# A change to a kernel

A Trainium2 kernel in Tile for eight cores. Each change is traced through the code before it is run; then its result is given, and at the end why.

## The inputs

From the reference program:

~~~python
D_MODEL = 1024
BATCH = 1
SEQ = 512
DEPTH = 1
GRID_W = 64
CTX_LEN = 256
N_HEADS = 4
D_KEY = D_MODEL // 2
D_VAL = D_MODEL
HEAD_K = D_KEY // N_HEADS
HEAD_V = D_VAL // N_HEADS
DECAY_RANK = 16
DECAY_TAU = 16.0
CHUNK = 64
D_CONV = D_MODEL
CONV_W = 3
D_FF = ((-(-8 * D_MODEL // 3)) + 255) // 256 * 256
EPS = 1e-6
IN_SPLITS = (D_KEY, D_KEY, D_VAL, D_VAL, 2 * DECAY_RANK, D_CONV, D_CONV, D_CONV, D_MODEL, D_MODEL)
N_IN = sum(IN_SPLITS)
kernel_name = "hybrid_gla_shortconv_dit_block"
_drawn_inputs = setup_float32
def setup_float32(seed: int = 0) -> dict:
    key = jax.random.key(0)
    ks = jax.random.split(key, 20)
    nrm = lambda k, shape, s: jax.random.normal(k, shape, jnp.float32) * s
    return {
        "x": nrm(ks[0], (BATCH, SEQ, D_MODEL), 1.0),
        "c": nrm(ks[1], (BATCH, D_MODEL), 1.0),
        "ctx": nrm(ks[2], (BATCH, CTX_LEN, D_MODEL), 1.0),
        "c_ctx": nrm(ks[3], (D_MODEL,), 1.0),
        "w_ada": nrm(ks[4], (DEPTH, D_MODEL, 6 * D_MODEL), 0.5 * D_MODEL ** -0.5),
        "b_ada": nrm(ks[5], (DEPTH, 6 * D_MODEL), 0.01),
        "g_mix": 1.0 + nrm(ks[6], (DEPTH, D_MODEL), 0.02),
        "w_in": nrm(ks[7], (DEPTH, D_MODEL, N_IN), D_MODEL ** -0.5),
        "w_dec_up": nrm(ks[8], (DEPTH, 2, DECAY_RANK, D_KEY), DECAY_RANK ** -0.5),
        "b_dec": nrm(ks[9], (DEPTH, 2, D_KEY), 0.1),
        "g_head": 1.0 + nrm(ks[10], (DEPTH, HEAD_V), 0.02),
        "w_gla_out": nrm(ks[11], (DEPTH, D_VAL, D_MODEL), D_VAL ** -0.5),
        "w_conv": nrm(ks[12], (DEPTH, CONV_W, D_CONV), CONV_W ** -0.5),
        "w_conv_out": nrm(ks[13], (DEPTH, D_CONV, D_MODEL), D_CONV ** -0.5),
        "w_mix_out": nrm(ks[14], (DEPTH, D_MODEL, D_MODEL), D_MODEL ** -0.5),
        "g_ffn": 1.0 + nrm(ks[15], (DEPTH, D_MODEL), 0.02),
        "w_ffn_in": nrm(ks[16], (DEPTH, D_MODEL, 2 * D_FF), D_MODEL ** -0.5),
        "w_ffn_out": nrm(ks[17], (DEPTH, D_FF, D_MODEL), D_FF ** -0.5),
        "g_final": 1.0 + nrm(ks[18], (D_MODEL,), 0.02),
    }
def setup_float32(seed=0):
    import zlib
    import numpy as np
    out = dict(_drawn_inputs(seed))
    spreads = {}
    factors = {'ctx': 14.554,
     'c_ctx': 22.611,
     'b_ada': 4.45,
     'g_mix': 6.622,
     'w_dec_up': 3.214,
     'b_dec': 64.0,
     'g_head': 176.717,
     'g_ffn': 64.0,
     'g_final': 23.818}
    for name, (base, spread) in spreads.items():
        noise = np.random.default_rng([zlib.crc32(name.encode()), seed]).standard_normal(out[name].shape)
        drawn = base * np.exp(spread * noise) if base else spread * noise
        out[name] = __import__('jax').numpy.asarray(drawn.astype(out[name].dtype))
    for name, factor in factors.items():
        out[name] = (out[name] * factor).astype(out[name].dtype)
    return out
def setup_inputs():
    return {k: jnp.asarray(v).astype(jnp.bfloat16) for k, v in setup_float32(0).items()}
~~~

## The kernel

This version passes the check below. Lines that stand in the diff are not repeated here, as marked.

~~~python
from contextlib import ExitStack
from concourse import mybir
import concourse.bass as bass
ACT = mybir.ActivationFunctionType
ALU = mybir.AluOpType
ENG = mybir.EngineType
BF = mybir.dt.bfloat16
F32 = mybir.dt.float32
U16 = mybir.dt.uint16
EPS = 1e-6
CORES = ("core_a", "core_b", "hbm")
HEAD = ("core_a", "core_b")
def input_shard_spec():
    return {
        "w_dec_up": (None, None, None, HEAD),
        "b_dec": (None, None, HEAD),
        "g_head": (None, "hbm"),
        "w_conv": (None, None, CORES),
        "w_gla_out": (None, None, CORES),
        "w_conv_out": (None, None, CORES),
        "w_mix_out": (None, None, CORES),
        "w_ffn_out": (None, CORES, None),
        "g_final": (("core_b", "hbm"),),
    }
def kernel(tc, ins, outs):
    nc = tc.nc
    out = outs[0]
    V, A, P, TE, SP = nc.vector, nc.scalar, nc.gpsimd, nc.tensor, nc.sync
    pid = SP.partition_id()
    pid_v = V.partition_id()
    with ExitStack() as es:
        sb = es.enter_context(tc.sbuf_pool(name="sb", bufs=1))
        ps = es.enter_context(tc.psum_pool(name="ps", bufs=1))
        TAGS = {"ot": "xs", "w1s": "xn", "pt": "hT", "on0": "wada1", "on1": "xc",
                "fa00": "ek0", "fa01": "eq0", "fa02": "ek1", "fa10": "eq1", "fa11": "wc", "fa12": "ekk1",
                "ccs": "ek0", "t1": "eq0", "u": "ek1", "uc": "eq1", "tga": "ekk1", "tgb": "ekk2", "gs": "sp",
                "chs": "wc", "u0": "wc", "rB0": "Sall0", "rB1": "Sall1"}
        def T(name, shape, dt=BF):
            return sb.tile(shape, dt, name=name, tag=TAGS.get(name, name))
        def PSUM(tag, n):
            def mk(name, shape=(128, 512), dt=F32):
                return ps.tile(list(shape), dt, name=name, tag=tag, bufs=n)
            return mk
        PA, PB, PC = PSUM("A", 4), PSUM("B", 2), PSUM("C", 2)
        mod1g = T("mod1g", [128, 8, 4], F32)
        mod2g = T("mod2g", [128, 8, 4], F32)
        convg = T("convg", [128, 8, 512])
        ogg = [T(f"ogg{i}", [128, 8, 256]) for i in range(2)]
        ssg = [T(f"ssg{i}", [128, 8, 2], F32) for i in range(2)]
        mgg = [T(f"mgg{i}", [128, 8, 256]) for i in range(2)]
        x1g = [T(f"x1g{i}", [128, 8, 256]) for i in range(2)]
        s1g = [T(f"s1g{i}", [128, 8, 2], F32) for i in range(2)]
        fssg = [T(f"fssg{i}", [128, 8, 1], F32) for i in range(2)]
        pg, fing = ogg, mgg
        shared = [mod1g, mod2g, convg, *ogg, *ssg, *mgg, *x1g, *s1g, *fssg]
        cc = es.enter_context(
            tc.collective(replica_groups=[list(range(8))], shared_outs=[t[:] for t in shared], sems=len(shared) + 4)
        )
        sems = iter(cc.sems)
        es.enter_context(tc.manual_schedule(engines={ENG.PE, ENG.Activation, ENG.DVE, ENG.Pool, ENG.SP}))
        def gather(dst, src, pat="R p f -> S p R f", kind="repeat"):
            sem = next(sems)
            inc = cc.remote_dma_broadcast_einops(dst[:], src, remote_sem=sem, **{kind: pat})
            cc.wait_inc(sem, inc, acquire=[dst[:]])
        def ld(t, ap, eng=SP):
            eng.dma_start(out=t, in_=ap)
        nhalf = T("nhalf", [128, 8], F32)
        P.memset(nhalf[:], -0.5)
        def rpow(o, i, eps, n):
            t = T("rp_" + str(len(rp_n)), [128, 8], F32)
            rp_n.append(0)
            P.tensor_scalar(t[:, 0:n], i, eps, None, ALU.add)
            P.tensor_tensor(o, t[:, 0:n], nhalf[:, 0:n], ALU.pow)
        rp_n = []
        par1 = T("par1", [16, 128])
        par2 = T("par2", [128, 128])
        wada1 = T("wada1", [128, 8, 256])
        xs = T("xs", [128, 4, 1024])
# ... lines 79 to 89 stand in the diff
        ld(par2[0:8, :], ins["g_mix"][0, :].rearrange("(k p) -> k p", p=128), A)
        ld(par2[8:56, :], ins["b_ada"][0, :].rearrange("(k p) -> k p", p=128), A)
        ident = T("ident", [128, 128])
        ones = T("ones", [128, 128])
        masks = T("masks", [128, 2, 64])
        inc = [T(f"inc{d}", [128, 2, 64]) for d in range(2)]
        Md = [T(f"Md{d}", [128, 2, 64]) for d in range(2)]
        Mu = [T(f"Mu{d}", [128, 128]) for d in range(2)]
        V.memset(ident[:], 0.0)
        V.memset(wup32[:], 0.0)
        V.memset(ones[:], 1.0)
        V.memset(masks[:], 1.0)
        for d in range(2):
            V.memset(inc[d][:], 0.0)
            for hf in range(2):
                V.memset(inc[d][64 * hf:64 * hf + 64, hf, :], 1.0)
            V.memset(Mu[d][:], 1.0)
        P.affine_select(out=ident[:], in_=ident[:], pattern=[[-1, 128]], compare_op=ALU.not_equal,
                        fill=1.0, base=0, channel_multiplier=1)
        for d in range(2):
            pt_, cm_ = (1, -1) if d == 0 else (-1, 1)
            for hf in range(2):
                sl = slice(64 * hf, 64 * hf + 64)
                P.affine_select(out=inc[d][sl, hf, :], in_=inc[d][sl, hf, :], pattern=[[pt_, 64]],
                                compare_op=ALU.is_ge, fill=0.0, base=0, channel_multiplier=cm_)
                P.affine_select(out=masks[sl, d, :], in_=masks[sl, d, :], pattern=[[pt_, 64]],
                                compare_op=ALU.is_ge, fill=0.0, base=0, channel_multiplier=cm_)
            P.affine_select(out=Mu[d][:], in_=Mu[d][:], pattern=[[-pt_, 128]], compare_op=ALU.is_gt, fill=0.0,
                            base=0, channel_multiplier=-cm_)
        rep = T("rep", [32, 4, 32])
        V.tensor_copy(rep[:], ident[0:32, 0:32].unsqueeze(1).to_broadcast([32, 4, 32]))
        for d in range(2):
            V.tensor_copy(Md[d][:], inc[d][:])
            for hf in range(2):
                sub = slice(64 * hf + 32 * d, 64 * hf + 32 * d + 32)
                V.tensor_scalar(Md[d][sub, hf, :], Md[d][sub, hf, :], -1.0, None, ALU.add)
                V.memset(Md[d][sub, hf, 31 + d:32 + d], 1.0)
        for d in range(2):
            ld(wup32[16 * d:16 * d + 16, 128 * d:128 * d + 128], ins["w_dec_up"][0, d, :, :])
        ld(par2[56:64, :], ins["g_ffn"][0, :].rearrange("(k p) -> k p", p=128))
        ld(par2[64:65, :], ins["g_head"][:, :])
        ld(par2[65:68, :], ins["w_conv"][0, :, :])
        ld(bd[:], ins["b_dec"][:, :, :].rearrange("o d k -> o (d k)"))
        cp = PC("cp", [128, 16], BF)
        TE.transpose(cp[:], par1[:], ident[0:16, 0:16])
        cth = T("cth", [128, 16], F32)
        cs = T("cs", [128, 2, 8])
# ... lines 137 to 143 stand in the diff
                TE.matmul(m1p[:, t, :], lhsT=wada1[:, k, t * 128:(t + 1) * 128], rhs=cs[:, :, k], start=(k == 0), stop=(k == 7))
# ... lines 145 to 150 stand in the diff
        ld(w_dd[:], w_in[0, :, 3072:3104].rearrange("(k p) n -> p k n", p=128))
        def win(t, start, n=128):
            ld(t, w_in[0, :, bass.ds(start, n)].rearrange("(k p) n -> p k n", p=128))
            return t
        hd = (pid // 2) * 128
        w_kv = T("w_kv", [128, 8, 256])
        win(w_kv[:, :, 0:128], hd + 512)
        w_q = T("w_q", [128, 8, 128])
        win(w_q[:], hd)
        win(w_kv[:, :, 128:256], pid * 128 + 1024)
        ws = {}
        for name, c0 in (("g", 2048), ("cc", 4128), ("ch", 5152), ("cb", 3104), ("ga", 6176), ("gb", 7200)):
            ws[name] = T("w_" + name, [128, 8, 128])
            win(ws[name][:], pid * 128 + c0)
            if name == "cb":
                wada2 = T("wada2", [128, 8, 512])
                ld(wada2[:], ins["w_ada"][0, :, bass.ds(pid * 512 + 2048, 512)].rearrange("(k p) n -> p k n", p=128))
        xown = T("xown", [128, 4, 128])
        ld(xown[:], ins["x"][0, :, bass.ds(pid * 128, 128)].rearrange("(t p) n -> p t n", p=128))
        wo = {}
        for name in ("w_conv_out", "w_gla_out", "w_mix_out"):
            wo[name] = T("s_" + name, [128, 8, 128])
            ld(wo[name][:], ins[name][0, :, :].rearrange("(k p) n -> p k n", p=128))
        w1 = T("w1", [128, 8, 2, 352])
        for half in range(2):
            ld(w1[:, :, half, :], ins["w_ffn_in"][0, :, bass.ds(pid * 352 + 2816 * half, 352)].rearrange("(k p) n -> p k n", p=128))
        w2 = T("w2", [128, 3, 1024])
        ld(w2[:, 0:2, :], ins["w_ffn_out"][0, 0:256, :].rearrange("(k p) n -> p k n", p=128))
# ... lines 179 to 233 stand in the diff
        V.tensor_tensor(Am[:], m1v[:, 8:16, :], b1p[:].unsqueeze(2).to_broadcast([128, 8, 2]), ALU.add)
        V.tensor_tensor(Am[:], Am[:], col("gmix", 0, 8).unsqueeze(2).to_broadcast([128, 8, 2]), ALU.mult)
        V.tensor_tensor(Bm[:], m1v[:, 0:8, :], col("bada", 0, 8).unsqueeze(2).to_broadcast([128, 8, 2]), ALU.add)
        hT = T("hT", [128, 8, 512])
# ... lines 238 to 244 stand in the diff
        def proj(pt, w, rhs, ks=range(8)):
            for k in ks:
# ... lines 247 to 253 stand in the diff
        bdr = bd[:].unsqueeze(1).to_broadcast([1, 2, 256])
        def zp_mm(j, mk):
            zp = mk(f"zp{j}", [128, 2, 256])
            TE.matmul(zp[:], lhsT=ones[0:1, :], rhs=bdr, start=True, stop=False)
            for t in range(2):
                tok = (2 * j + t) * 128
                TE.matmul(zp[:, t, :], lhsT=dds[:, tok:tok + 128], rhs=wup[:], start=False, stop=(t == 1))
            A.activation(sp[:, 2 * j:2 * j + 2, :, :].rearrange("p t d k -> p (t d k)"), zp[:].rearrange("p t n -> p (t n)"),
                         ACT.Softplus, scale=-1.0)
        I16 = 1.0 / 16.0
# ... lines 264 to 297 stand in the diff
        ctp = PC("ctp", [128, 2, 2, 128])
        for d in range(2):
            for t in range(2):
                more = t == d
                TE.matmul(ctp[:, d, t, :], lhsT=sp[:, t, d, :], rhs=Mu[d][:], start=True, stop=not more)
                if more:
                    TE.matmul(ctp[:, d, t, :], lhsT=sp[:, 1 - t, d, :], rhs=ones[:], start=False, stop=True)
        ek = [T(f"ek{d}", [128, 512], F32) for d in range(2)]
        eq = [T(f"eq{d}", [128, 512], F32) for d in range(2)]
        emid = [T(f"emid{d}", [128, 8], F32) for d in range(2)]
        edec = [T(f"edec{d}", [128, 8], F32) for d in range(2)]
        ke = [T(f"ke{d}", [128, 8, 64]) for d in range(2)]
        kk = [T(f"kk{d}", [128, 8, 64]) for d in range(2)]
        qe = [T(f"qe{d}", [128, 8, 64]) for d in range(2)]
        qi = [T(f"qi{d}", [128, 8, 64]) for d in range(2)]
        wc = T("wc", [128, 2, 256], F32)
        kkc = T("kkc", [128, 2, 256])
        vs = T("vs", [128, 6, 128])
        sT = T("sT", [128, 2, 4, 128])
        P.memset(sT[:], 0.0)
        kkT = T("kkT", [128, 2, 6, 128])
        def flat(t):
            return t[:].rearrange("p n c -> p (n c)")
        def v_proj(p, h, n):
# ... lines 322 to 331 stand in the diff
        vcp = kvc[:, 256:512].rearrange("p (t n) -> p t n", t=2)
        v_proj(vcp, hc, 2)
        lo, hi = slice(0, 32), slice(32, 64)
        scp = []
        for d in range(2):
            eqv = eq[d][:].rearrange("p (n c) -> p n c", c=64)
            ekv = ek[d][:].rearrange("p (n c) -> p n c", c=64)
            mc, oc = (31, 63) if d == 0 else (32, 0)
            A.activation(eq[d][:], flat(dfp[d]), ACT.Exp, scale=-I16)
            A.activation(ek[d][:], flat(dfp[d]), ACT.Exp, scale=I16)
            V.tensor_copy(emid[d][:], eqv[:, :, mc])
            V.tensor_tensor(edec[d][:], eqv[:, :, mc], eqv[:, :, oc], ALU.mult)
            V.memset(eqv[:, :, mc:mc + 1], 1.0)
# ... lines 345 to 354 stand in the diff
            P.tensor_tensor(qi[d][:], qe[d][:], emid[d][:].unsqueeze(2).to_broadcast([128, 8, 64]), ALU.mult)
        for d in range(2):
            sc = PC(f"scp{d}", [128, 4, 2, 64])
            qa, qb = (hi, lo) if d == 0 else (lo, hi)
            o0 = 32 * d
            for pr in range(4):
                TE.matmul(sc[:, pr, :, qa], lhsT=ke[d][:, 2 * pr:2 * pr + 2, :].rearrange("p a b -> p (a b)"), rhs=qe[d][:, 2 * pr:2 * pr + 2, qa],
                          start=True, stop=True)
                for hf in range(2):
                    n, b = 2 * pr + hf, 64 * hf
# ... lines 365 to 371 stand in the diff
                TE.transpose(kt[:, 2 + t, :], kk[d][:, 2 * t:2 * t + 2, :].rearrange("p n c -> p (n c)"), ident[:])
            if d == 0:
                A.copy(kkT[:, d, :, :], kt[:])
# ... lines 375 to 386 stand in the diff
        for d in range(2):
# ... lines 388 to 401 stand in the diff
        proj(chp, ws["ch"], hT)
        def state(step):
            for d in range(2):
                n = step if d == 0 else 7 - step
                V.scalar_tensor_tensor(Sall[d][:, step + 1, :], Sall[d][:, step, :], edec[d][:, n:n + 1], kvt[(d, step)], ALU.mult, ALU.add)
        def select(d):
            qa, qb = (hi, lo) if d == 0 else (lo, hi)
            o0 = 32 * d
            for hf in range(2):
                b = 64 * hf
                for rows, q in ((slice(b, b + 64), qa), (slice(b + o0, b + o0 + 32), qb)):
                    nr = rows.stop - rows.start
                    V.copy_predicated(sT[rows, d, :, b + q.start:b + q.stop], masks[rows, d, q].unsqueeze(1).to_broadcast([nr, 4, 32]).bitcast(U16),
                                      scp[d][rows, :, hf, q])
        select(0)
        select(1)
        for step in range(4):
            state(step)
        for d in range(2):
            A.copy(Sb[d][:, 0:4, :], Sall[d][:, 0:4, :])
        for step in range(4, 7):
            state(step)
        A.activation(sg[:], gp[:], ACT.Silu)
        for d in range(2):
            A.copy(Sb[d][:, 4:8, :], Sall[d][:, 4:8, :])
        gh16 = T("gh16", [128, 1], F32)
        V.tensor_scalar(gh16[:], col("ghead"), 16.0, None, ALU.mult)
# ... lines 429 to 434 stand in the diff
            for j in range(2):
                pr = 2 * h2 + j
                for d in range(2):
                    TE.matmul(op[:, 2 * j:2 * j + 2, :], lhsT=vs[:, 2 + pr, :], rhs=sT[:, d, pr, :], start=(j == 0 and d == 0), stop=False)
            for n in range(4 * h2, 4 * h2 + 4):
                i = n - 4 * h2
                for d in range(2):
                    TE.matmul(op[:, i, :], lhsT=Sb[d][:, n if d == 0 else 7 - n, :], rhs=qi[d][:, n, :], start=False, stop=(i == 3 and d == 1))
            opf = flat(op)
            osq = T(f"osq{h2}", [128, 256])
            A.activation(osq[:], opf, ACT.Square)
            V.scalar_tensor_tensor(og[h2][:], opf, gh16[:], sg[:, h2 * 256:(h2 + 1) * 256], ALU.mult, ALU.mult)
            gather(ogg[h2], og[h2][:])
            ssp = PB(f"ssp{h2}", [128, 2])
            for t in range(2):
                TE.matmul(ssp[:, t:t + 1], lhsT=osq[:, t * 128:(t + 1) * 128], rhs=ones[:, 0:1], start=True, stop=True)
# ... lines 451 to 485 stand in the diff
        rhs_ = {}
        def rpre(i):
            hs = T(f"hs{i}", [128, 4, 2], F32)
            rh = T(f"rh{i}", [128, 4, 2])
            sv = ssg[i][:].rearrange("p (h v) t -> p h v t", v=2)
            V.tensor_tensor(hs[:], sv[:, :, 0, :], sv[:, :, 1, :], ALU.add)
            for hh in range(2):
                hv = slice(2 * hh, 2 * hh + 2)
                P.tensor_tensor(rh[:, hv, :], hs[:, hv, :], nhalf[:, 0:4].rearrange("p (a b) -> p a b", a=2), ALU.pow)
            rhs_[i] = rh
        def rnorm(i):
            rh = rhs_[i]
            rB = T(f"rB{i}", [128, 4, 256])
            on = T(f"on{i}", [128, 8, 256])
            for hh in range(2):
                rp = PB(f"rp{i}{hh}", [128, 2, 2, 128])
                for j in range(2):
                    for t in range(2):
                        TE.matmul(rp[:, j, t, :], lhsT=rh[:, 2 * hh + j, t:t + 1].to_broadcast([128, 128]), rhs=ident[:], start=True, stop=True)
                A.copy(rB[:, 2 * hh:2 * hh + 2, :], rp[:].rearrange("p j t n -> p j (t n)"))
                for h in range(2 * hh, 2 * hh + 2):
                    V.tensor_tensor(on[:, 2 * h:2 * h + 2, :], ogg[i][:, 2 * h:2 * h + 2, :],
                                    rB[:, h, :].unsqueeze(1).to_broadcast([128, 2, 256]), ALU.mult)
            return on
        def gla_out(i, on):
            sl = slice(256 * i, 256 * i + 256)
            ygp = PA(f"ygp{i}", [128, 256])
            proj(ygp, wo["w_gla_out"], on)
            mg = T(f"mg{i}", [128, 256], F32)
            V.scalar_tensor_tensor(mg[:], tg["ga"][:, sl], 1.0, ygp[:], ALU.add, ALU.mult)
            V.tensor_tensor(mgb[i][:], mg[:], t1[:, sl], ALU.add)
            gather(mgg[i], mgb[i][:])
        MT = [(0, 128), (128, 256), (256, 352)]
        w1s = T("w1s", [128, 8, 2, 352])
        gs = T("gs", [128, 2, 512])
        def scale_w1(ks):
            for k in ks:
                V.tensor_scalar(w1s[:, k, :, :], w1[:, k, :, :], A2[:, k:k + 1], None, ALU.mult)
        def scale_w2(ms):
# ... lines 525 to 534 stand in the diff
        gla_out(0, on0)
        on1 = rnorm(1)
        gla_out(1, on1)
        m2 = T("m2", [128, 32], F32)
        V.tensor_tensor(m2[:], mod2g[:].rearrange("p r t -> p (r t)"), col("bada", 16, 32), ALU.add)
        gt1 = T("gt1", [128, 1], F32)
        V.tensor_scalar(gt1[:], m2[:, bass.ds(pid_v, 1)], 0.5, None, ALU.mult)
        sh2b = T("sh2b", [128, 8])
        V.tensor_copy(sh2b[:], m2[:, 8:16])
        gt2b = T("gt2b", [128, 8])
# ... lines 545 to 556 stand in the diff
            mxp = PA(f"mxp{i}", [128, 256])
            proj(mxp, wo["w_mix_out"], mgg[i])
            x1 = T(f"x1_{i}", [128, 256])
            V.scalar_tensor_tensor(x1[:], mxp[:], gt1[:], xoT[:, sl], ALU.mult, ALU.add)
            gather(x1g[i], x1[:])
            xq = T(f"xq{i}", [128, 256])
            A.activation(xq[:], x1[:], ACT.Square)
            s1p = PC(f"s1p{i}", [128, 2])
            for t in range(2):
                TE.matmul(s1p[:, t:t + 1], lhsT=xq[:, t * 128:(t + 1) * 128], rhs=ones[:, 0:1], start=True, stop=True)
# ... lines 567 to 584 stand in the diff
            s1 = T(f"s1_{i}", [128, 2], F32)
            V.tensor_reduce(s1[:], s1g[i][:].rearrange("p r t -> p t r"), axis=mybir.AxisListType.X, op=ALU.add)
            rr = T(f"rr{i}", [128, 2], F32)
            P.tensor_tensor(rr[:], s1[:], nhalf[:, 0:2], ALU.pow)
            r1p = PC(f"r1p{i}", [128, 2, 128])
            for t in range(2):
                TE.matmul(r1p[:, t, :], lhsT=rr[:, t:t + 1].to_broadcast([128, 128]), rhs=identf[:], start=True, stop=True)
            r1 = T(f"r1_{i}", [128, 256], F32)
            A.copy(r1[:], flat(r1p))
            r1s[i] = r1
            x1o[i] = T(f"x1o{i}", [128, 2, 128])
            V.tensor_copy(x1o[i][:], x1g[i][:, bass.ds((pid_v % 4) * 2, 2), bass.ds((pid_v // 4) * 128, 128)])
        def ffn1(i, m):
            sl = slice(256 * i, 256 * i + 256)
            a, b = MT[m]
            n = b - a
            fp = PA(f"fp{i}{m}", [128, 2, 256])
            for half in range(2):
                for k in range(8):
                    TE.matmul(fp[0:n, half, :], lhsT=w1s[:, k, half, a:b], rhs=x1g[i][:, k, :], start=(k == 0), stop=(k == 7))
            if m == 0 and i == 0:
                ffn_norm(0)
                ffn_norm(1)
            fa = T(f"fa{i}{m}", [128, 2, 256], F32)
            V.tensor_tensor(fa[0:n], fp[0:n], r1s[i][0:n, :].unsqueeze(1).to_broadcast([n, 2, 256]), ALU.mult)
            fs = T(f"fs{i}{m}", [128, 256])
            A.activation(fs[0:n], fa[0:n, 0, :], ACT.Silu, bias=bf[0:n, 0, m:m + 1])
            V.scalar_tensor_tensor(f[0:n, m, sl], fa[0:n, 1, :], bf[0:n, 1, m:m + 1], fs[0:n], ALU.add, ALU.mult)
        pt = T("pt", [128, 2, 8, 256])
        def ffn2(i):
            for t in range(2):
                tok = 256 * i + 128 * t
                for ch in range(2):
                    pp2 = PA(f"pp{i}{t}{ch}")
                    for m, (a, b) in enumerate(MT):
                        n = b - a
                        TE.matmul(pp2[:], lhsT=f[0:n, m, tok:tok + 128], rhs=w2[0:n, m, ch * 512:(ch + 1) * 512], start=(m == 0), stop=(m == 2))
                    dst = pt[:, i, 4 * t + 2 * ch:4 * t + 2 * ch + 2, :].rearrange("p a b -> p (a b)")
                    if ch == 0:
                        A.copy(dst, pp2[:])
                    else:
                        V.tensor_copy(dst, pp2[:])
            gather(pg[i], pt[:, i, :, :], pat="R p S f -> S p R f", kind="rearrange")
        def total(i):
            xf = PB(f"xf{i}", [128, 256])
            for j in range(2):
                TE.matmul(xf[:, j * 128:(j + 1) * 128], lhsT=x1o[i][:, j, :], rhs=ident[:], start=(j == 0), stop=False)
            for s in range(8):
# ... lines 633 to 642 stand in the diff
            V.tensor_reduce(fs2[:], fssg[i][:].rearrange("p (t c) o -> p t (c o)", c=4), axis=mybir.AxisListType.X, op=ALU.add)
            rf = T(f"rf{i}", [128, 2], F32)
            rpow(rf[:], fs2[:], 1024.0 * EPS, 2)
# ... lines 646 to 655 stand in the diff
        ffn1(1, 2)
        total(0)
        ffn2(1)
        final(0)
        total(1)
        final(1)
~~~

## The check

Each version is built for the chip and then run in the instruction-level simulator with its race detector on. The run must end, and the outputs must be finite and agree with the reference within bounds. A version can fail by a data race, a semaphore race, a deadlock, NaN or inf, wrong values, a read of memory that it has not written, or a refusal by the build. The simulator fills memory that was never written with NaN and refuses most reads of bytes that still belong to an earlier tile. Tile gives a tile its slot at its first write; tiles of one tag take their slots in the order in which the code first writes them, while other ready work may be reordered; a deadlock over slots is found when the kernel is built.

## Change 1, to the kernel above

~~~diff
--- before.py
+++ after.py
@@ -79,11 +79,11 @@
         xc = T("xc", [128, 2, 1024])
         wup32 = T("wup32", [32, 256])
         bd = T("bd", [1, 256])
-        ld(wada1[:], ins["w_ada"][0, :, bass.ds(pid * 256, 256)].rearrange("(k p) n -> p k n", p=128))
         ld(par1[0:8, :], ins["c"][0, :].rearrange("(k p) -> k p", p=128), A)
         ld(par1[8:16, :], ins["c_ctx"][:].rearrange("(k p) -> k p", p=128), A)
         for tt in range(4):
             ld(xs[:, tt, :], ins["x"][0, tt * 128:(tt + 1) * 128, :])
+        ld(wada1[:], ins["w_ada"][0, :, bass.ds(pid * 256, 256)].rearrange("(k p) n -> p k n", p=128))
         ld(xc[:], ins["ctx"][0, :, :].rearrange("(t p) n -> p t n", p=128))
         PROW = {"gmix": 0, "bada": 8, "gffn": 56, "ghead": 64, "wconv": 65}
         NPAR = 68
@@ -137,7 +137,49 @@
         A.activation(cth[:], cp[:], ACT.Tanh, scale=0.5)
         V.scalar_tensor_tensor(cs[:].rearrange("p a b -> p (a b)"), cth[:], 1.0, cp[:], ALU.add, ALU.mult)
         warm = T("warm", [128, 1], F32)
-        A.activation(warm[:], ones[:, 0:1], ACT.Softplus)
+        junk = T("junk", [128, 256])
+        ssx = T("ssx", [128, 6], F32)
+        rx = T("rx", [128, 6], F32)
+        xn = T("xn", [128, 6, 1024])
+        xtp = [PA(f"xtp{j}", [128, 2, 512], BF) for j in range(4)]
+        xcp = []
+        def srct(i):
+            return xs[:, i, :] if i < 4 else xc[:, i - 4, :]
+        def stat(i):
+            if i in (0, 1, 3, 5):
+                A.activation(xn[:, i, :], srct(i), ACT.Square, accum_out=ssx[:, i:i + 1])
+            else:
+                V.scalar_tensor_tensor(xn[:, i, :], srct(i), 1.0, srct(i), ALU.mult, ALU.mult, accum_out=ssx[:, i:i + 1])
+            rpow(rx[:, i:i + 1], ssx[:, i:i + 1], 1024.0 * EPS, 1)
+        def norm(i):
+            V.tensor_scalar(xn[:, i, :], srct(i), rx[:, i:i + 1], 32.0, ALU.mult, ALU.mult)
+        def trans(i):
+            for k in range(8):
+                dst = xtp[k // 2][:, k % 2, i * 128:(i + 1) * 128] if i < 4 else xcp[k // 4][:, k % 4, (i - 4) * 128:(i - 3) * 128]
+                TE.transpose(dst, xn[:, i, k * 128:(k + 1) * 128], ident[:])
+        def heat(n):
+            hp = PC("heat")
+            for _ in range(n):
+                TE.matmul(hp[:], lhsT=ident[:], rhs=wada1[:, 0:2, :].rearrange("p a b -> p (a b)"), start=True, stop=True)
+        wupp = PC("wupp", [128, 256])
+        TE.matmul(wupp[:], lhsT=rep[:].rearrange("p a b -> p (a b)"), rhs=wup32[:], start=True, stop=True)
+        wup = T("wup", [128, 256])
+        pp = PC("pp", [128, 128], BF)
+        TE.transpose(pp[:, 0:NPAR], par2[0:NPAR, :], ident[0:NPAR, 0:NPAR])
+        pcol = T("pcol", [128, NPAR], F32)
+        def col(name, i=0, n=1):
+            return pcol[:, PROW[name] + i:PROW[name] + i + n]
+        stat(0)
+        stat(1)
+        stat(2)
+        norm(0)
+        trans(0)
+        norm(1)
+        trans(1)
+        stat(3)
+        norm(2)
+        trans(2)
+        norm(3)
         m1p = PC("m1p", [128, 2, 2])
         for t in range(2):
             for k in range(8):
@@ -145,6 +187,7 @@
         m1s = T("m1s", [128, 4], F32)
         V.tensor_scalar(m1s[:], m1p[:].rearrange("p a b -> p (a b)"), 0.5, None, ALU.mult)
         gather(mod1g, m1s[:])
+        trans(3)
         w_in = ins["w_in"]
         w_dd = T("w_dd", [128, 8, 32])
         P.memset(w_dd[0:1, 0, 0:1], 0.0)
@@ -179,55 +222,19 @@
         ld(w2[0:96, 2, :], ins["w_ffn_out"][0, 256:352, :])
         gfin = T("gfin", [128, 256])
         ld(gfin[:], ins["g_final"][:].partition_broadcast(128))
-        junk = T("junk", [128, 256])
-        ssx = T("ssx", [128, 6], F32)
-        rx = T("rx", [128, 6], F32)
-        xn = T("xn", [128, 6, 1024])
-        xtp = [PA(f"xtp{j}", [128, 2, 512], BF) for j in range(4)]
-        xcp = []
-        def srct(i):
-            return xs[:, i, :] if i < 4 else xc[:, i - 4, :]
-        def stat(i):
-            if i in (0, 1, 3, 4, 5):
-                A.activation(xn[:, i, :], srct(i), ACT.Square, accum_out=ssx[:, i:i + 1])
-            else:
-                V.scalar_tensor_tensor(xn[:, i, :], srct(i), 1.0, srct(i), ALU.mult, ALU.mult, accum_out=ssx[:, i:i + 1])
-            rpow(rx[:, i:i + 1], ssx[:, i:i + 1], 1024.0 * EPS, 1)
-        def norm(i):
-            V.tensor_scalar(xn[:, i, :], srct(i), rx[:, i:i + 1], 32.0, ALU.mult, ALU.mult)
-        def trans(i):
-            for k in range(8):
-                dst = xtp[k // 2][:, k % 2, i * 128:(i + 1) * 128] if i < 4 else xcp[k // 4][:, k % 4, (i - 4) * 128:(i - 3) * 128]
-                TE.transpose(dst, xn[:, i, k * 128:(k + 1) * 128], ident[:])
-        wpp = PC("wpp")
-        for _ in range(9):
-            TE.matmul(wpp[:], lhsT=ident[:], rhs=wada1[:, 0:2, :].rearrange("p a b -> p (a b)"), start=True, stop=True)
-        wupp = PC("wupp", [128, 256])
-        TE.matmul(wupp[:], lhsT=rep[:].rearrange("p a b -> p (a b)"), rhs=wup32[:], start=True, stop=True)
-        wup = T("wup", [128, 256])
-        pp = PC("pp", [128, 128], BF)
-        TE.transpose(pp[:, 0:NPAR], par2[0:NPAR, :], ident[0:NPAR, 0:NPAR])
-        pcol = T("pcol", [128, NPAR], F32)
-        def col(name, i=0, n=1):
-            return pcol[:, PROW[name] + i:PROW[name] + i + n]
-        stat(0)
-        stat(1)
-        stat(2)
-        norm(0)
-        trans(0)
-        norm(1)
-        trans(1)
-        stat(3)
+        xcp.extend(PB(f"xcp{j}", [128, 4, 256], BF) for j in range(2))
+        stat(5)
+        stat(4)
+        A.activation(warm[:], ones[:, 0:1], ACT.Softplus)
+        heat(4)
         V.tensor_copy(pcol[:], pp[:, 0:NPAR])
         V.tensor_copy(wup[:], wupp[:])
         b1p = T("b1p", [128, 8], F32)
         V.tensor_scalar(b1p[:], col("bada", 8, 8), 1.0, None, ALU.add)
-        norm(2)
-        trans(2)
-        norm(3)
-        trans(3)
-        stat(4)
-        stat(5)
+        norm(5)
+        trans(5)
+        norm(4)
+        trans(4)
         m1v = mod1g[:].rearrange("p r (t c) -> p (r t) c", c=2)
         Am = T("Am", [128, 8, 2], F32)
         Bm = T("Bm", [128, 8, 2], F32)
@@ -238,7 +245,7 @@
         hc = T("hc", [128, 8, 256])
         for k in range(8):
             pin = xtp[k // 2][:, k % 2, :]
-            if k % 2 == 0 or k == 7:
+            if k < 4:
                 V.tensor_scalar(hT[:, k, :], pin, Am[:, k, 0:1], Bm[:, k, 0:1], ALU.mult, ALU.add)
             else:
                 A.activation(hT[:, k, :], pin, ACT.Identity, scale=Am[:, k, 0:1], bias=Bm[:, k, 0:1])
@@ -247,7 +254,7 @@
                 TE.matmul(pt[:], lhsT=w[:, k, :], rhs=rhs[:, k, :], start=(k == 0), stop=(k == 7))
         dds = T("dds", [128, 768])
         def dd_proj(p, h):
-            for i, k in enumerate((0, 2, 4, 6, 7, 1, 3, 5)):
+            for i, k in enumerate((0, 4, 1, 2, 5, 3, 6, 7)):
                 j = i % 4
                 TE.matmul(p[32 * j:32 * j + 32, :], lhsT=w_dd[:, k, :], rhs=h[:, k, :], start=(i < 4), stop=(i >= 4))
         sp = T("sp", [128, 6, 2, 128])
@@ -264,34 +271,24 @@
         ddp = PC("ddp")
         dd_proj(ddp, hT)
         A.copy(dds[:, 256:768], ddp[:])
-        norm(4)
-        norm(5)
+        for k in range(8):
+            V.tensor_scalar(hc[:, k, :], xcp[k // 4][:, k % 4, :], Am[:, k, 1:2], Bm[:, k, 1:2], ALU.mult, ALU.add)
         kp = PA("kp")
         proj(kp, w_kv[:, :, 0:128], hT, range(0, 3))
-        zp_mm(1, PB)
-        zp_mm(2, PB)
-        xcp.extend(PB(f"xcp{j}", [128, 4, 256], BF) for j in range(2))
-        trans(4)
-        trans(5)
-        for k in range(8):
-            pin = xcp[k // 4][:, k % 4, :]
-            if k in (2, 5, 7):
-                A.activation(hc[:, k, :], pin, ACT.Identity, scale=Am[:, k, 1:2], bias=Bm[:, k, 1:2])
-            else:
-                V.tensor_scalar(hc[:, k, :], pin, Am[:, k, 1:2], Bm[:, k, 1:2], ALU.mult, ALU.add)
+        zp_mm(1, PA)
+        zp_mm(2, PA)
         proj(kp, w_kv[:, :, 0:128], hT, range(3, 8))
-        qp = PA("qp")
-        proj(qp, w_q, hT, range(0, 3))
         ddc = PC("ddc", [128, 256])
         dd_proj(ddc, hc)
         V.tensor_copy(dds[:, 0:256], ddc[:])
-        proj(qp, w_q, hT, range(3, 6))
+        qp = PA("qp")
+        proj(qp, w_q, hT, range(0, 3))
         zp_mm(0, PC)
         A.activation(warm[:], ones[:, 0:1], ACT.Exp)
-        proj(qp, w_q, hT, range(6, 8))
+        proj(qp, w_q, hT, range(3, 8))
         dfp = []
         for d in range(2):
-            p = PA(f"df{d}", [128, 4, 128])
+            p = PB(f"df{d}", [128, 4, 128])
             for t in range(4):
                 TE.matmul(p[:, t, :], lhsT=sp[:, 2 + t, d, :], rhs=Md[d][:].rearrange("p a b -> p (a b)"), start=True, stop=True)
             dfp.append(p)
@@ -322,10 +319,9 @@
             for t in range(n):
                 for k in range(8):
                     TE.matmul(p[:, t, :], lhsT=h[:, k, t * 128:(t + 1) * 128], rhs=w_kv[:, k, 128:256], start=(k == 0), stop=(k == 7))
-        vp = PB("vp", [128, 4, 128])
+        vp = PA("vp", [128, 4, 128])
         v_proj(vp, hT, 4)
-        V.tensor_copy(vs[:, 2:6, :], vp[:])
-        kvc = PB("kvc", [128, 512])
+        kvc = PA("kvc", [128, 512])
         kcp = kvc[:, 0:256]
         for k in range(8):
             TE.matmul(kcp, lhsT=w_kv[:, k, 0:128], rhs=hc[:, k, :], start=(k == 0), stop=(k == 7))
@@ -345,10 +341,11 @@
             V.scalar_tensor_tensor(flat(qe[d]), qp[:], 128.0 ** -0.5, eq[d][:], ALU.mult, ALU.mult)
             V.memset(ekv[:, :, mc:mc + 1], 1.0)
             V.tensor_tensor(flat(ke[d]), kp[:], ek[d][:], ALU.mult)
-            (V if d == 0 else P).tensor_tensor(kk[d][:], ke[d][:], eqv[:, :, oc:oc + 1].to_broadcast([128, 8, 64]), ALU.mult)
+            V.tensor_tensor(kk[d][:], ke[d][:], eqv[:, :, oc:oc + 1].to_broadcast([128, 8, 64]), ALU.mult)
             if d == 1:
                 A.activation(wc[:].rearrange("p a b -> p (a b)"), ctp[:].rearrange("p d t n -> p (d t n)"), ACT.Exp, scale=-I16)
                 V.tensor_tensor(kkc[:], kcp.unsqueeze(1).to_broadcast([128, 2, 256]), wc[:], ALU.mult)
+                A.copy(vs[:, 2:6, :], vp[:])
                 A.copy(vs[:, 0:2, :], vcp)
                 A.activation(warm[:], ones[:, 0:1], ACT.Silu)
         for d in range(2):
@@ -365,7 +362,7 @@
                     TE.matmul(sc[b + o0:b + o0 + 32, pr, hf, qb], lhsT=ke[d][:, n, qb], rhs=qe[d][:, n, qb], start=True, stop=True)
             scp.append(sc)
         for d in range(2):
-            kt = PA(f"kTp{d}", [128, 6, 128], BF)
+            kt = PB(f"kTp{d}", [128, 6, 128], BF)
             for t in range(2):
                 TE.transpose(kt[:, t, :], kkc[:, d, t * 128:(t + 1) * 128], ident[:])
             for t in range(4):
@@ -375,12 +372,10 @@
             else:
                 V.tensor_copy(kkT[:, d, :, :], kt[:])
         ccp = PA("ccp")
-        proj(ccp, ws["cc"], hT)
-        ccs = T("ccs", [128, 512], F32)
-        A.copy(ccs[:], ccp[:])
+        proj(ccp, ws["cc"], hT, range(0, 3))
         Sall = [T(f"Sall{d}", [128, 8, 128], F32) for d in range(2)]
         Sb = [T(f"Sb{d}", [128, 8, 128]) for d in range(2)]
-        s0p = PB("s0p", [128, 2, 128])
+        s0p = PC("s0p", [128, 2, 128])
         for d in range(2):
             for t in range(2):
                 TE.matmul(s0p[:, d, :], lhsT=kkT[:, d, t, :], rhs=vs[:, t, :], start=(t == 0), stop=(t == 1))
@@ -388,14 +383,17 @@
             A.copy(Sall[d][:, 0, :], s0p[:, d, :])
         kvt = {}
         for d in range(2):
-            kvp = [mk(f"kv{d}{hf}", [128, 4, 128]) for hf, mk in ((0, PA), (1, PA if d == 0 else PB))]
+            kvp = [mk(f"kv{d}{hf}", [128, 4, 128]) for hf, mk in ((0, PA if d == 0 else PB), (1, PA if d == 0 else PB))]
             for pr in range(4) if d == 0 else range(3, -1, -1):
                 for hf in range(2):
                     n = 2 * pr + hf
                     sl = slice(64 * hf, 64 * hf + 64)
                     TE.matmul(kvp[hf][:, pr, :], lhsT=kkT[sl, d, 2 + pr, :], rhs=vs[sl, 2 + pr, :], start=True, stop=True)
                     kvt[(d, n if d == 0 else 7 - n)] = kvp[hf][:, pr, :]
-        gp = PA("gp")
+        proj(ccp, ws["cc"], hT, range(3, 8))
+        ccs = T("ccs", [128, 512], F32)
+        A.copy(ccs[:], ccp[:])
+        gp = PC("gp")
         proj(gp, ws["g"], hT)
         sg = T("sg", [128, 512], F32)
         chp = PA("chp")
@@ -429,6 +427,9 @@
         u = T("u", [128, 8, 64], F32)
         uc = T("uc", [128, 8, 64], F32)
         V.tensor_tensor(flat(u), chp[:], ccs[:], ALU.mult)
+        V.tensor_scalar(flat(uc), flat(u), col("wconv", 1), None, ALU.mult)
+        V.scalar_tensor_tensor(uc[:, :, 1:64], u[:, :, 0:63], col("wconv", 0), uc[:, :, 1:64], ALU.mult, ALU.add)
+        V.scalar_tensor_tensor(uc[:, :, 0:63], u[:, :, 1:64], col("wconv", 2), uc[:, :, 0:63], ALU.mult, ALU.add)
         og = [T(f"og{i}", [128, 256]) for i in range(2)]
         for h2 in range(2):
             op = PC(f"op{h2}", [128, 4, 64])
@@ -451,35 +452,19 @@
             ssr = T(f"ssr{h2}", [128, 2], F32)
             V.tensor_scalar(ssr[:], ssp[:], 128.0 * EPS, None, ALU.add)
             gather(ssg[h2], ssr[:])
-        u0 = T("u0", [128, 8, 64], F32)
-        A.mul(flat(uc), flat(u), col("wconv", 1))
-        A.mul(flat(u0), flat(u), col("wconv", 0))
-        P.tensor_tensor(uc[:, :, 1:64], u0[:, :, 0:63], uc[:, :, 1:64], ALU.add)
+        identf = T("identf", [128, 128], F32)
+        V.tensor_scalar(identf[:], ident[:], 32.0, None, ALU.mult)
         cbp = PA("cbp")
         proj(cbp, ws["cb"], hT)
-        V.scalar_tensor_tensor(uc[:, :, 0:63], u[:, :, 1:64], col("wconv", 2), uc[:, :, 0:63], ALU.mult, ALU.add)
         cm = T("cm", [128, 512])
         V.tensor_tensor(cm[:], cbp[:], flat(uc), ALU.mult)
         gather(convg, cm[:])
         tg = {}
-        for name in ("ga", "gb"):
+        def gate(name):
             p = PA(name + "p")
             proj(p, ws[name], hT)
             tg[name] = T("t" + name, [128, 512], F32)
             A.activation(tg[name][:], p[:], ACT.Tanh, scale=0.5)
-        m2p = PB("m2p", [128, 4])
-        for t in range(4):
-            for k in range(8):
-                TE.matmul(m2p[:, t:t + 1], lhsT=wada2[:, k, t * 128:(t + 1) * 128], rhs=cs[:, 0, k:k + 1], start=(k == 0), stop=(k == 7))
-        m2s = T("m2s", [128, 4], F32)
-        V.tensor_scalar(m2s[:], m2p[:], 0.5, None, ALU.mult)
-        xop = PC("xop", [128, 4, 128], BF)
-        for t in range(4):
-            TE.transpose(xop[:, t, :], xown[:, t, :], ident[:])
-        xoT = T("xoT", [128, 512])
-        A.copy(xoT[:], flat(xop))
-        identf = T("identf", [128, 128], F32)
-        V.tensor_scalar(identf[:], ident[:], 32.0, None, ALU.mult)
         t1 = T("t1", [128, 512], F32)
         mgb = [T(f"mgb{i}", [128, 256]) for i in range(2)]
         rpbs = {}
@@ -525,10 +510,23 @@
             for m in ms:
                 n = MT[m][1] - MT[m][0]
                 V.tensor_tensor(w2[0:n, m, :], w2[0:n, m, :], gs[0:n, :, :].rearrange("p a b -> p (a b)"), ALU.mult)
+        gate("ga")
         rpre(0)
         rpre(1)
+        m2p = PC("m2p", [128, 4])
+        for t in range(4):
+            for k in range(8):
+                TE.matmul(m2p[:, t:t + 1], lhsT=wada2[:, k, t * 128:(t + 1) * 128], rhs=cs[:, 0, k:k + 1], start=(k == 0), stop=(k == 7))
+        m2s = T("m2s", [128, 4], F32)
+        V.tensor_scalar(m2s[:], m2p[:], 0.5, None, ALU.mult)
         gather(mod2g, m2s[:])
         on0 = rnorm(0)
+        gate("gb")
+        xop = PC("xop", [128, 4, 128], BF)
+        for t in range(4):
+            TE.transpose(xop[:, t, :], xown[:, t, :], ident[:])
+        xoT = T("xoT", [128, 512])
+        A.copy(xoT[:], flat(xop))
         ycp = PA("ycp")
         proj(ycp, wo["w_conv_out"], convg)
         V.scalar_tensor_tensor(t1[:], tg["gb"][:], 1.0, ycp[:], ALU.add, ALU.mult)
@@ -545,12 +543,21 @@
         V.tensor_copy(gt2b[:], m2[:, 24:32])
         A2 = T("A2", [128, 8], F32)
         V.scalar_tensor_tensor(A2[:], m2[:, 16:24], 1.0, col("gffn", 0, 8), ALU.add, ALU.mult)
-        scale_w1(range(0, 3))
         for hh in range(2):
             gr = PB(f"gr{hh}", [128, 4, 128])
             for j in range(4):
                 TE.matmul(gr[:, j, :], lhsT=gt2b[:, 4 * hh + j:4 * hh + j + 1].to_broadcast([128, 128]), rhs=ident[:], start=True, stop=True)
             A.copy(gs[:, hh, :], flat(gr))
+        bfp = PC("bfp", [128, 2, 3])
+        for half in range(2):
+            for m, (a, b) in enumerate(MT):
+                for k in range(8):
+                    TE.matmul(bfp[0:b - a, half, m:m + 1], lhsT=w1[:, k, half, a:b], rhs=sh2b[:, k:k + 1], start=(k == 0), stop=(k == 7))
+        bf = T("bf", [128, 2, 3], F32)
+        A.copy(bf[:, :, 0:2], bfp[:, :, 0:2])
+        A.copy(bf[0:96, :, 2:3], bfp[0:96, :, 2:3])
+        scale_w1(range(0, 8))
+        heat(2)
         x1s = []
         for i in range(2):
             sl = slice(256 * i, 256 * i + 256)
@@ -567,18 +574,9 @@
             s1r = T(f"s1r{i}", [128, 2], F32)
             V.tensor_scalar(s1r[:], s1p[:], 128.0 * EPS, None, ALU.add)
             gather(s1g[i], s1r[:])
-            if i == 0:
-                scale_w1(range(3, 6))
-            else:
-                scale_w1(range(6, 8))
-        bfp = PC("bfp", [128, 2, 3])
-        for half in range(2):
-            for m, (a, b) in enumerate(MT):
-                for k in range(8):
-                    TE.matmul(bfp[0:b - a, half, m:m + 1], lhsT=w1[:, k, half, a:b], rhs=sh2b[:, k:k + 1], start=(k == 0), stop=(k == 7))
-        bf = T("bf", [128, 2, 3], F32)
-        A.copy(bf[:, :, 0:2], bfp[:, :, 0:2])
-        A.copy(bf[0:96, :, 2:3], bfp[0:96, :, 2:3])
+            if i == 1:
+                scale_w2(range(3))
+        heat(5)
         f = T("f", [128, 3, 512])
         r1s, x1o = {}, {}
         def ffn_norm(i):
@@ -633,10 +631,10 @@
                 TE.matmul(xf[:], lhsT=ident[:], rhs=pg[i][:, s, :], start=False, stop=(s == 7))
             xg = T(f"xg{i}", [128, 256])
             fss = T(f"fss{i}", [128, 1], F32)
+            A.activation(junk[:], xf[:], ACT.Square, accum_out=fss[:])
             V.tensor_tensor(xg[:], xf[:], gfin[:], ALU.mult)
-            A.activation(junk[:], xf[:], ACT.Square, accum_out=fss[:])
+            gather(fssg[i], fss[:])
             gather(fing[i], xg[:])
-            gather(fssg[i], fss[:])
         ot = T("ot", [128, 4, 1024])
         def final(i):
             fs2 = T(f"fs2{i}", [128, 2], F32)
@@ -646,10 +644,9 @@
             for t in range(2):
                 tt = 2 * i + t
                 V.tensor_scalar(ot[:, tt, :], fing[i][:, 4 * t:4 * t + 4, :].rearrange("p a b -> p (a b)"), rf[:, t:t + 1], 32.0, ALU.mult, ALU.mult)
-                ld(out[0, tt * 128:(tt + 1) * 128, :], ot[:, tt, :])
+                ld(out[0, tt * 128:(tt + 1) * 128, :], ot[:, tt, :], SP if t == 0 or i == 0 else A)
         for m in range(3):
             ffn1(0, m)
-            scale_w2([m])
         ffn1(1, 0)
         ffn2(0)
         ffn1(1, 1)
~~~

### Trace

**Step 1. The hunks, in the diff's order.**
1. The `wada1` load moves behind the `par1` and `xs` loads on SP. Same bytes.
2. `junk`, `ssx`, `rx`, `xn`, `xtp`, `stat`, `norm`, `trans`, `wupp` and `pp` move ahead of `m1p`. `heat(n)` appears: a tag C tile written from `ident` and `wada1`.
3. `trans(3)` follows the `mod1g` gather.
4. `xcp` is made earlier (tag B), then `stat(5)`, `stat(4)`, `heat(4)`, and the copies of `pp` and `wupp`.
5. The engine split for `hT` changes, and with it the k order in `dd_proj`.
6. `hc` comes from VectorE alone; `zp1`, `zp2`, `vp`, `kvc` go to tag A; `df0`, `df1`, `kTp0`, `kTp1` to B; `s0p`, `gp` to C; `kv10`, `kv11` to B.
7. `kk[1]` moves to VectorE, `vs[:, 2:6]` to ScalarE, and `ccp` is split at k = 3.
8. The convolution moves to VectorE and `u0` goes; `identf` moves up; the gates become `gate(name)`; `m2p` goes from B to C; `xop` moves.
9. `bfp` and all of `scale_w1` move ahead of the mix loop; `heat(2)` and `heat(5)` are added; `scale_w2(range(3))` moves to i = 1.
10. The `fssg` gather precedes the `fing` gather; one output store goes out on ScalarE.

**Step 2. The `wada1` load.** Is it read before it is written? Its readers are the `m1p` matmuls and `heat`, both later in the code, and the tracked dependency orders them behind the DMA. This closes.

**Step 3. Tag C at the start.** `PC = PSUM("C", 2)`, so two slots. In write order the tiles are now `cp`, `wupp`, `pp`, `m1p`, `heat`.
- `cp` takes slot 0. It is read by the Tanh and by the `cs` instruction.
- `wupp` takes slot 1, written by `TE.matmul(wupp[:], ...)`.
- `pp` takes slot 0 once `cs` is computed.
- `m1p` needs a slot that `wupp` or `pp` holds.

Who reads those two? `V.tensor_copy(pcol[:], pp[:, 0:NPAR])` and `V.tensor_copy(wup[:], wupp[:])`, both after `heat(4)`. Ahead of them in VectorE's written order stands `V.tensor_scalar(m1s[:], m1p[:]...)`, which needs `m1p`. The circle is: `m1p` matmul, slot, pcol or wup copy, VectorE queue, `m1s`, `m1p` matmul.

In the old order `m1p` came before `wupp` and `pp`, so the circle is new. `tc.manual_schedule` lists DVE and PE, which reads as the written order being kept. If ready VectorE work could be taken early, the two copies have their data and could break this circle. The finding therefore rests on the meaning of that call, and the remaining places matter.

**Step 4. Tags A and B in the middle.** Tag A has four slots: `xtp0` to `xtp3`, then `kp`, `zp1`, `zp2`, `qp`, `vp`, `kvc`, `ccp`, `kv00`, `kv01`, `chp`. The `xtp` tiles are read out into `hT`. `zp1` and `zp2` are read by Softplus and give way to `vp` and `kvc`. `kp` is read by `ke` and gives way to `ccp`. `qp` and `vp` are read before `kv00` and `kv01`.

Tag B has two slots: `xcp0`, `xcp1`, `df0`, `df1`, `kTp0`, `kTp1`, `kv10`, `kv11`. Each pair is read out before the next pair is needed, by instructions that do not depend on the next pair. No circle here.

**Step 5. Tag C around `s0p`.** `scp0` and `scp1` hold both slots when `s0p` is written. Their readers, `select(0)` and `select(1)`, stand later in the code. Do the selects need anything after `s0p`? They read `scp` and `masks` and write `sT`, and the VectorE work in front of them ends with the `kkT[:, 1]` copy from `kTp1`, transposed earlier. TensorE waits, VectorE goes on, and the slot comes free. `gp` then follows `scp1`. This one closes.

**Step 6. `heat` and the storage of `wada1`.** `TAGS` contains `"on0": "wada1"`, and pool `sb` has `bufs=1`. So `wada1` and `on0` share one slot, and `on0` gets it only after the last access of `wada1`. What is that last access? In the old code it lay in the `m1p` and `wpp` matmuls, long before `rnorm(0)`. Now `heat` reads `rhs=wada1[:, 0:2, :]...`, and it is called three times:
- `heat(4)` before `rnorm(0)`, harmless;
- `heat(2)` after `scale_w1(range(0, 8))`;
- `heat(5)` after the mix loop.

`on0 = rnorm(0)` stands before the last two. The first write is `V.tensor_tensor(on[:, 2 * h:2 * h + 2, :], ogg[i]...)` with h = 0. It must wait for `heat(2)` and `heat(5)`. On TensorE, `gla_out(0, on0)` runs `proj(ygp, wo["w_gla_out"], on)`, which reads `on0` and is written ahead of both heats.

The circle: the `on0` write waits for the release of `wada1`; the release waits for `heat(5)`; `heat(5)` is behind the `ygp0` matmuls on TensorE; those wait for `on0`.

**Step 7. Does reordering rescue step 6?** Could `heat(5)` be pulled ahead of `ygp0`, being ready work? Its tile is of tag C, and tiles of one tag are first written in code order: `bfp`, `heat`, `s1p0`, `s1p1`, `heat`. The write of `s1p0` reads `xq0`, from `x1`, from `mxp0`, from `mgg[0]`, gathered from `mgb[0]`, computed from `ygp0`, which reads `on0`. So the second late heat must follow a tile that depends on `on0`. The circle stands whichever ready work is taken first.

**Step 8. Could it show as a read of another tile's bytes?** That would need `on0` to be written into the slot while `wada1` still has accesses to come. The release of a tile depends on all its accessors, and the late heats are among them, so the slot is never handed over and no stale read happens.

**Step 9. The rest, briefly.** `m2p` in tag C follows `op0` and `op1`, both read out. The convolution's VectorE operands are in SBUF, with [128, 1] scalars from `pcol`. `bfp` reads `w1` and `sh2b`, written before it. Moving `scale_w2` whole to i = 1 leaves `w2` scaled before `ffn2(0)`. The store on ScalarE is an ordinary DMA queue; the Trainium skill says the SP and ACT queues run on the same engines. No earlier fault appears.

**Step 10. Weighing.** Two circles over slots were found. The one in tag C at `m1p` holds if the written order is kept. The one between `on0` and `wada1` holds on every order that tag C allows. Both are met when slots are assigned, before any value is computed. The forecast is a deadlock found when the kernel is built.

Verdict before the run: it deadlocks (chance of passing: 3 in 100).

### Result

The version deadlocked.

~~~text
concourse.bass_interp.DeadlockException: Deadlock detected!
Tile m1p_260 (needed by I-261, InstMatmult from kernel.py::186) is waiting for a slot of tag 'C' of pool 'ps' (bufs=2); all of that tag's slots are held by pp_213, wupp_210.
If the tiles on a line above must be live at the same time, raise bufs= for their tag or give some of them another tag.
Core 0, ins I-262, InstMatmult from kernel.py::186 deadlocked waiting for instruction I-261, InstMatmult from kernel.py::186 to start in instruction I-262
Core 0, ins I-263, InstMatmult from kernel.py::186 deadlocked waiting for instruction I-262, InstMatmult from kernel.py::186 to start in instruction I-263
Core 0, ins I-270, InstMatmult from kernel.py::186 deadlocked waiting for instruction I-269, InstMatmult from kernels/tile_own_c
~~~

## Trying a fix

Step 3 found it: m1p_260, needed by I-261 at kernel.py::186, waits for tag C while pp_213 and wupp_210 hold both slots (bufs=2). The message's last line is cut. Both copies must precede m1s. The circle of step 6, still unreached, needs late heats that leave wada1 alone.

~~~diff
--- before.py
+++ after.py
@@ -158,8 +158,8 @@
                 dst = xtp[k // 2][:, k % 2, i * 128:(i + 1) * 128] if i < 4 else xcp[k // 4][:, k % 4, (i - 4) * 128:(i - 3) * 128]
                 TE.transpose(dst, xn[:, i, k * 128:(k + 1) * 128], ident[:])
-        def heat(n):
+        def heat(n, rhs):
             hp = PC("heat")
             for _ in range(n):
-                TE.matmul(hp[:], lhsT=ident[:], rhs=wada1[:, 0:2, :].rearrange("p a b -> p (a b)"), start=True, stop=True)
+                TE.matmul(hp[:], lhsT=ident[:], rhs=rhs, start=True, stop=True)
         wupp = PC("wupp", [128, 256])
         TE.matmul(wupp[:], lhsT=rep[:].rearrange("p a b -> p (a b)"), rhs=wup32[:], start=True, stop=True)
@@ -181,4 +181,6 @@
         trans(2)
         norm(3)
+        V.tensor_copy(pcol[:], pp[:, 0:NPAR])
+        V.tensor_copy(wup[:], wupp[:])
         m1p = PC("m1p", [128, 2, 2])
         for t in range(2):
@@ -227,7 +229,5 @@
         stat(4)
         A.activation(warm[:], ones[:, 0:1], ACT.Softplus)
-        heat(4)
-        V.tensor_copy(pcol[:], pp[:, 0:NPAR])
-        V.tensor_copy(wup[:], wupp[:])
+        heat(4, wada1[:, 0:2, :].rearrange("p a b -> p (a b)"))
         b1p = T("b1p", [128, 8], F32)
         V.tensor_scalar(b1p[:], col("bada", 8, 8), 1.0, None, ALU.add)
@@ -558,5 +558,5 @@
         A.copy(bf[0:96, :, 2:3], bfp[0:96, :, 2:3])
         scale_w1(range(0, 8))
-        heat(2)
+        heat(2, hT[:, 0, :])
         x1s = []
         for i in range(2):
@@ -577,5 +577,5 @@
             if i == 1:
                 scale_w2(range(3))
-        heat(5)
+        heat(5, hT[:, 0, :])
         f = T("f", [128, 3, 512])
         r1s, x1o = {}, {}
~~~

The copies now free both tag C slots before m1s can block VectorE. The last heat on wada1 precedes on0. The late heats read hT, already written; its slot passes to pt, first written in ffn2(0) after heat(5), so no new circle forms. No tile and no byte is added. The remaining slot orders close when recounted; a race or another fault hidden behind the build's stop is the remaining risk. Chance of passing: 82 in 100.

The patched version passed the check.

The run confirms that the build finds no deadlock and the check passes; the patched version was not run on a chip. The patch cures the fault for the check. "Both copies must precede m1s" is too strong: one copy ahead frees a slot for `m1p`. The moved copies add no wait for a load: change 1 already wrote the `wupp` matmul and the `pp` transpose ahead of the `m1p` matmuls on TensorE, so `m1s` already came after the `par2` and `wup32` loads. The late `heat` edits were not tested alone, so no run shows that they are necessary; the case for them is the code, in step 6.

## Why change 1 failed

A slot of a tag is given back only after the last access of its tile, and `tc.manual_schedule` keeps each listed engine's written order. The first half comes from Tile's slot rules; the message bears both out, since neither copy had run although its data did not depend on `m1p`. In the earlier passing kernel `m1p` was written before `wupp` and `pp`, which protected it.

On a chip. The build stops while the instructions are being ordered, so no program exists and nothing reaches a chip.

The trace in hindsight. Step 3 decided it, and the run bears it out. Its doubt about `tc.manual_schedule` is settled: VectorE did not take the copies early.

Step 1 is false in item 6: "`kv10`, `kv11` to B". `kv11` was already in B through `PA if d == 0 else PB`; only `kv10` moves. Item 1 speaks of "the `par1` and `xs` loads on SP"; the `par1` loads are issued with `A`, so on SP the `wada1` load passes only the four `xs` loads. Item 9 lets "all of `scale_w1`" move ahead of the mix loop; `scale_w1(range(0, 3))` already stood ahead of it, and only k = 3 to 7 come out of the loop. Nothing rested on any of these.

The second circle, of steps 6 and 7, follows from the code, but no run showed it: the message is about `m1p`, and the patched version removes both circles at once. There the late heats read `hT`, whose slot goes next to `pt`, first written in `ffn2(0)` after every `heat`.

Step 4 gave the order of slot reuse in tag A partly without support: `qe[1]`, the last reader of `qp`, is written before `ke[1]`, the last reader of `kp`, so the code does not show that it is `kp` that gives way to `ccp`. The deadlock does not turn on this.

To carry over. When tiles of a tag with few slots are created earlier than before, list the tag's first writes in the new order, and check that the readers freeing each slot do not stand, on their own engine, behind an instruction that needs the next tile. When a late read of an old tile is added, check which tile takes its slot by tag.
